# A change to a kernel

A Trainium2 kernel in raw Bass. Each change is traced through the code before it is run; then its result is given, and at the end why.

## The inputs

From the reference program:

~~~python
D_MODEL = 1024
BATCH = 1
SEQ = 512
DEPTH = 1
CHUNK = 64
N_MEM = 256
MIX_WIDTH = D_MODEL
M_WIDTH = MIX_WIDTH // 2
M_HEADS = 4
M_HDIM = M_WIDTH // M_HEADS
M_CONV = 4
F_BIAS_LO = 3.0
F_BIAS_HI = 6.0
R_WIDTH = MIX_WIDTH - M_WIDTH
R_HDIM = 64
R_HEADS = R_WIDTH // R_HDIM
R_DECAY_LORA = 64
R_AAA_LORA = 64
R_GATE_LORA = 160
DECAY_SCALE = math.exp(-0.5)
X_HEADS = 4
X_HDIM = D_MODEL // X_HEADS
D_FF = 2816
FFN_CONV = 3
NORM_EPS = 1e-6
GN_EPS = 64e-5
M_COLS = 4 * M_WIDTH + 2 * M_HEADS
R_COLS = 3 * R_WIDTH + R_DECAY_LORA + R_AAA_LORA + R_GATE_LORA
IN_COLS = M_COLS + R_COLS
MEM_LEN = 256
ROPE_THETA = 500000.0
EPS = 1e-6
NEG = -1e30
Q_BLOCK = 128
N_BRANCH = 3
BRANCH_WIDTH = 512
A_HEADS = 8
A_HEAD_DIM = 64
A_ROT = A_HEAD_DIM // 4
IDX_HEADS = 8
IDX_DIM = 64
IDX_ROT = IDX_DIM // 4
TOPK_MAX = 256
B_HEADS = 8
B_NOPE = 64
B_ROPE = 32
B_VDIM = 64
B_QK = B_NOPE + B_ROPE
B_Q_RANK = 384
B_KV_RANK = 256
M_HEAD_DIM = 128
_drawn_inputs = setup_inputs
def setup_inputs(seed=0):
    out = dict(first_inputs(seed))
    for name, value in second_inputs(seed + 1).items():
        if name != "x":
            out[name + "_2"] = value
    return out
def setup_inputs(seed=0):
    import zlib
    import numpy as np
    out = dict(_drawn_inputs(seed))
    spreads = {}
    factors = {'norm_mix': 2.811,
     'm_conv_b': 7.819,
     'm_norm_g': 6.73,
     'r_a0': 3.293,
     'r_kk': 8.0,
     'r_gn_g': 7.506,
     'r_gn_b': 6.72,
     'norm_x': 8.0,
     'norm_mem': 8.0,
     'norm_ffn': 3.866,
     'f_conv_b': 5.644,
     'norm_final': 2.756,
     'g_norm_2': 7.951,
     'g_qn_a_2': 8.0,
     'g_kn_a_2': 8.0,
     'g_cq_2': 8.0,
     'g_ckv_2': 8.0,
     'g_qn_b_2': 8.0,
     'g_kn_b_2': 8.0,
     'g_mem_2': 8.0,
     'g_qn_m_2': 8.0,
     'g_kn_m_2': 8.0}
    for name, (base, spread) in spreads.items():
        noise = np.random.default_rng([zlib.crc32(name.encode()), seed]).standard_normal(out[name].shape)
        drawn = base * np.exp(spread * noise) if base else spread * noise
        out[name] = __import__('jax').numpy.asarray(drawn.astype(out[name].dtype))
    for name, factor in factors.items():
        out[name] = (out[name] * factor).astype(out[name].dtype)
    return out
~~~

## The kernel

This version passes the check below. Parts that the changes do not touch are left out, as marked.

~~~python
import math
from collections import namedtuple
from contextlib import ExitStack, contextmanager
import numpy as np
import concourse.bass as bass
from concourse import mybir
F32 = mybir.dt.float32
F32R = mybir.dt.float32r
I32 = mybir.dt.int32
ALU = mybir.AluOpType
ACT = mybir.ActivationFunctionType
AX = mybir.AxisListType.X
P = 128
S = 512
# ... lines 15 to 17 left out
MEM = 256
# ... lines 19 to 51 left out
def padded(blocks, before=0):
# ... lines 53 to 55 left out
def weight_plan():
    plan = []
    def feats(name, mat, col, width, rows=D, step=P):
        for c in range(0, width, step):
            plan.append((name, feature_tile(mat, col + c, min(step, width - c), rows)))
    def toks(name, mat, col, rows=D, width=512):
# ... lines 62 to 69 left out
    for name in MIXER_FILLS:
        part, i = name[0], int(name[1])
        if part == "o":
            feats("m_o", "w_in", 3 * MW + i * P, P)
        else:
            feats("r_rkv", "w_in", M_COLS + "rkv".index(part) * RW + i * P, P)
# ... lines 76 to 126 left out
def vector_table(inputs):
    cols = []
    def put(name, vec, size=P, start=0):
        vec = np.asarray(vec).reshape(-1)
        VECTORS[name] = len(cols)
        for r in range(0, len(vec), size):
            c = np.zeros(P, np.float32)
            part = vec[r:r + size]
            c[start:start + len(part)] = part
# ... lines 136 to 206 left out
    def ge(self, n):
        return self.sem, self.base + n
    def all(self):
        return self.sem, self.base + self.total
class Kernel:
# ... lines 212 to 249 left out
    def const(self, name, rows=P):
# ... lines 251 to 267 left out
    def split_high(self, act, upto):
        while self.split_h < min(len(self.plan), upto):
# ... lines 270 to 273 left out
            self.nc.scalar.copy(self.parts[:, t % PARTS, 0, 0:w], self.ring[:, t % SLOTS, 0:w]).then_inc(self.high_ready, 1)
# ... lines 275 to 311 left out
    def emit(k, pe, t0, bank, arriving=None):
# ... lines 313 to 325 left out
    def __init__(self, name, emit, engine, take, tiles=1, then=None):
        self.name, self.emit, self.engine, self.take, self.tiles, self.then = name, emit, engine, take, tiles, then
def project(k, jobs, arriving=None, before=None, after=None, banks=8, beside=None, beside_at=None, first_act=None):
    taken = {"act": k.counter("bank_taken_act"), "dve": k.counter("bank_taken_dve")}
# ... lines 330 to 335 left out
    with k.stage() as block:
# ... lines 337 to 344 left out
        def _(pe):
            if arriving:
                arriving.pe(pe)
            for i, (job, (t0, t1)) in enumerate(zip(jobs, slots)):
                assert all(k.plan[t][0] == job.name for t in range(t0, t1))
                if beside and i == beside_at[1]:
                    pe.wait_ge(*taken[jobs[beside.nt - 1].engine].ge(nth[beside.nt - 1]))
                    beside.pe_sums(pe)
                if beside and i == beside_at[2]:
                    if i > 4:
                        pe.wait_ge(*taken[jobs[4].engine].ge(nth[4]))
# ... lines 356 to 358 left out
                if i >= banks:
                    pe.wait_ge(*taken[jobs[i - banks].engine].ge(nth[i - banks]))
                job.emit(k, pe, t0, k.banks[i % banks], None if i else arriving)
        def take_out(eng, name):
            chain = Chain(eng, k.counter(f"{name}_step"))
            for i, (job, (t0, t1)) in enumerate(zip(jobs, slots)):
                if name == "act":
                    if beside and i in beside_at:
                        (beside.act_squares, beside.act_roots, beside.act_parts)[beside_at.index(i)](eng)
                    k.split_high(eng, t1 + LEAD)
                if job.engine == name:
                    eng.wait_ge(k.tile_used, t1)
                    job.take(eng, chain, k.banks[i % banks]).then_inc(*taken[name].inc())
                for j in ([i - 1] if i else []) + ([i] if i == len(jobs) - 1 else []):
                    if name == "act" and jobs[j].then:
                        eng.wait_ge(*taken[jobs[j].engine].ge(nth[j]))
                        jobs[j].then(eng)
        @block.scalar
        def _(act):
            if arriving:
                if slots[0][0]:
                    k.split_high(act, slots[0][0] + LEAD)
                arriving.act(act)
            if first_act:
                first_act(act)
            take_out(act, "act")
        @block.vector
        def _(dve):
            if arriving:
                arriving.dve(dve)
            take_out(dve, "dve")
            if beside:
                beside.dve(dve)
        @block.gpsimd
        def _(pool):
            if arriving:
                if slots[0][0]:
                    k.split_low(pool, slots[0][0] + LEAD)
                arriving.pool(pool)
            if beside:
                k.split_low(pool, slots[beside_at[0]][0] + LEAD)
                beside.pool_squares(pool)
                k.split_low(pool, slots[beside_at[2]][0] + LEAD)
                beside.pool_parts(pool)
            k.split_low(pool, k.used + LEAD)
class Background:
    def __init__(self, k, jobs):
        self.k, self.jobs, self.first = k, jobs, k.used
        self.pe_at = self.act_at = 0
        self.alone = len(jobs)
# ... lines 409 to 415 stand in the diff
            i, kt = divmod(at, DT)
            t = self.first + i
            if kt == 0:
                assert k.plan[t][0] == self.jobs[i][0]
                pe.wait_ge(*k.tile_ready(t))
                before = [j for j in range(i) if self.bank(j) == self.bank(i)]
                if before:
                    pe.wait_ge(k.background_taken, self.taken + before[-1] + 1)
            hi, lo = k.slot(t)
            cols = slice(kt * P, (kt + 1) * P)
            last = product(k, k.banks[self.bank(i)], Halves(hi[:, cols], lo[:, cols]), k.h[:, kt, :], kt == 0, kt == DT - 1)
            self.pe_at = at + 1
            if kt == DT - 1:
                last.then_inc(k.tile_used, 1)
                k.used += 1
    def take(self, act, i):
        act.wait_ge(self.k.tile_used, self.first + i + 1)
        self.k.nc.scalar.copy(self.jobs[i][1], self.k.banks[self.bank(i)]).then_inc(self.k.background_taken, 1)
    def act(self, act, steps):
        for at in range(self.act_at, min(self.act_at + steps, DT * len(self.jobs))):
            i, kt = divmod(at, DT)
            if kt == 0:
                if i:
                    self.take(act, i - 1)
                self.k.split_high(act, self.first + i + 1 + LEAD)
            self.act_at = at + 1
    def finish(self, gating):
        k, rest = self.k, DT * len(self.jobs)
        self.alone = -(-self.pe_at // DT)
        with k.stage() as block:
            @block.tensor
            def _(pe):
                self.pe(pe, rest)
            @block.scalar
            def _(act):
                self.act(act, max(0, gating.tiles * DT + 1 - self.act_at))
                act.wait_ge(k.background_taken, self.taken + gating.tiles)
                gating.act_gated(act)
                self.act(act, rest)
                self.take(act, len(self.jobs) - 1)
            @block.vector
            def _(dve):
                gating.dve(dve)
            @block.gpsimd
            def _(pool):
# ... lines 461 to 502 left out
class Norms:
# ... lines 504 to 525 left out
        for i, (g, first, last, src, dst, rows, gain) in enumerate(self.tiles):
# ... lines 527 to 536 left out
        G = self.named
# ... lines 538 to 548 left out
        k, nc, G, n, nt, per, tiles = self.k, self.k.nc, self.named, self.n, self.nt, self.per, self.tiles
        for i, (g, first, last, src, dst, rows, gain) in enumerate(tiles):
# ... lines 551 to 563 left out
        k, nc, G, n, nt, per, tiles = self.k, self.k.nc, self.named, self.n, self.nt, self.per, self.tiles
# ... lines 565 to 568 left out
    def act_wide(self, act, begin, end):
        k, nc, G, n, nt, per, tiles = self.k, self.k.nc, self.named, self.n, self.nt, self.per, self.tiles
        for g in range(self.plain + begin, self.plain + end):
# ... lines 572 to 575 left out
            for h in range(per):
                last = nc.scalar.copy(self.wide[:, m % self.W, :, h * RHD:(h + 1) * RHD] if per == 2 else self.wide[:, m % self.W, :, 0:rows],
                                      self.st[:, :, g * per + h:g * per + h + 1].to_broadcast([P, nt, RHD if per == 2 else rows]))
            last.then_inc(*G("wide_ready").inc())
    def act_parts(self, act):
        k, nc, G, n, nt, per, tiles = self.k, self.k.nc, self.named, self.n, self.nt, self.per, self.tiles
        if self.split:
            for i, (g, first, last, src, dst, rows, gain) in enumerate(tiles):
                act.wait_ge(*G("whole_ready").ge(i + 1))
                nc.scalar.copy(dst.hi, self.whole[0:rows, i % self.N, :]).then_inc(*G("norm_high").inc())
# ... lines 586 to 591 left out
        k, nc, G, n, nt, per, tiles = self.k, self.k.nc, self.named, self.n, self.nt, self.per, self.tiles
        for i, (g, first, last, src, dst, rows, gain) in enumerate(tiles):
# ... lines 594 to 601 left out
        k, nc, G, n, nt, per, tiles = self.k, self.k.nc, self.named, self.n, self.nt, self.per, self.tiles
# ... lines 603 to 613 left out
        k, nc, G, n, nt, per, tiles = self.k, self.k.nc, self.named, self.n, self.nt, self.per, self.tiles
# ... lines 615 to 618 left out
        for i, (g, first, last, src, dst, rows, gain) in enumerate(tiles):
# ... lines 620 to 638 left out
        k, nc, G = self.k, self.k.nc, self.named
# ... lines 640 to 647 left out
        k, nc, G, n, nt, per, tiles = self.k, self.k.nc, self.named, self.n, self.nt, self.per, self.tiles
# ... lines 649 to 664 left out
        k, nc, G, n, nt, per, tiles = self.k, self.k.nc, self.named, self.n, self.nt, self.per, self.tiles
# ... lines 666 to 682 left out
        k, nc, G, n, nt, per, tiles = self.k, self.k.nc, self.named, self.n, self.nt, self.per, self.tiles
# ... lines 684 to 699 left out
        k, nc, G, per = self.k, self.k.nc, self.named, self.per
# ... lines 701 to 707 left out
        k, nc, G, n, nt, per, tiles = self.k, self.k.nc, self.named, self.n, self.nt, self.per, self.tiles
# ... lines 709 to 754 left out
def head_norms(k, items, n=S, room=None, beside=None, kept=None):
    norm_stage(k, [(size, [(x, x, rows, k.vec(gain))]) for x, rows, per, size, gain in items], n, items[0][2], room, beside, kept)
# ... lines 757 to 767 left out
class Gating:
    def __init__(self, k, y, z, sg, dst, tiles):
        self.k, self.y, self.z, self.sg, self.dst, self.tiles = k, y, z, sg, dst, tiles
    def act_gated(self, act):
        G = self.k.counter
        for t in range(self.tiles):
            self.k.nc.scalar.activation(self.z[:, t, :], self.z[:, t, :], ACT.Silu).then_inc(*G("silu_ready").inc())
        for t in range(self.tiles):
            act.wait_ge(*G("gated_ready").ge(t + 1))
            self.k.nc.scalar.copy(self.dst.hi[:, t, :], self.z[:, t, :]).then_inc(*G("high_made").inc())
    def act_gates(self, act):
        G = self.k.counter
# ... lines 780 to 790 left out
class Splitting:
# ... lines 792 to 799 left out
    def act(self, act):
        for t in range(self.tiles):
            self.k.nc.scalar.copy(self.dst.hi[:, t, :], self.src[:, t, :]).then_inc(*self.k.counter("high_made").inc())
# ... lines 803 to 810 left out
    def __init__(self, name, x, bank, engine, take, n=S, ktiles=DT):
        self.name, self.x, self.engine, self.do_take, self.n, self.ktiles = name, x, engine, take, n, ktiles
        self.tiles, self.banks = -(-ktiles // 8), [bank]
# ... lines 814 to 821 left out
class TokenFill:
    def __init__(self, name, x, tokens, banks, dst, ktiles=DT, width=512):
        self.name, self.x, self.banks, self.dst, self.ktiles, self.width = name, x, banks, dst, ktiles, width
        self.engine, self.nt, self.per = "act", tokens // P, SLOT // width
# ... lines 826 to 834 left out
    def take(self, k, eng, chain):
        for t in range(self.nt):
            ins = k.nc.scalar.copy(self.dst[:, t, :], k.banks[self.banks[t]][:, 0:self.width])
        return ins
class Fill:
# ... lines 840 to 847 left out
    def taken(self, j):
        return self.counters[self.jobs[j].engine].ge(sum(job.engine == self.jobs[j].engine for job in self.jobs[:j + 1]))
    def pe(self, pe, steps):
        k = self.k
        for j, i in self.plan[self.at_pe:self.at_pe + steps]:
            job = self.jobs[j]
            t, ends = self.first[j] + job.steps[i][0], job.steps[i][1]
            if i == 0:
                before = {self.jobs[b].engine: b for b in range(j) if set(self.jobs[b].banks) & set(job.banks)}
                for b in before.values():
                    pe.wait_ge(*self.taken(b))
# ... lines 859 to 923 left out
def mlstm(k, h_in, arriving, qk, v, o, rkv, wa, gd, lora, lora_g, pairs, rooms, core, raw):
    nc, G, y = k.nc, k.counter, k.y
# ... lines 926 to 942 left out
        bank = FILLS[i % 2]
# ... lines 944 to 962 left out
    arrived = lambda pair, part: fill.taken(names.index(f"{part}{pair.p}"))
# ... lines 964 to 1000 left out
    def take_top(act, h):
# ... lines 1002 to 1004 left out
        nc.scalar.copy(topb[:], k.banks[SPREAD]).then_inc(*G("spread_taken").inc())
    def take_low(act, h):
# ... lines 1007 to 1009 left out
        nc.scalar.copy(lowb[:], k.banks[SPREAD]).then_inc(*G("spread_taken").inc())
# ... lines 1011 to 1018 left out
    def norm_functions(act, h, step):
        if step == 0:
# ... lines 1021 to 1023 left out
            nc.scalar.copy(hm[:], k.banks[NUM]).then_inc(*G("hidden_ready").inc())
# ... lines 1025 to 1045 left out
    def norm_end(dve, chain, h):
        chain(nc.vector.scalar_tensor_tensor(out=hm[:], in0=hm[:], scalar=k.vec("m_norm_g", h), in1=rs, op0=ALU.mult, op1=ALU.mult))
        dve.wait_ge(*fill.taken(names.index(f"o{h}")))
# ... lines 1049 to 1066 left out
    with k.stage() as block:
# ... lines 1068 to 1080 left out
        def _(pe):
# ... lines 1082 to 1089 left out
            pe.wait_ge(*fill.taken(VALUES))
# ... lines 1091 to 1124 left out
            pe.wait_ge(*fill.taken(LAST - 1))
# ... lines 1126 to 1130 left out
            pe.wait_ge(*fill.taken(LAST))
# ... lines 1132 to 1144 left out
        def _(act):
            chain = Chain(act, G("act_step"))
            arriving.act(act)
            for t in range(2 * MH + 1):
                fill.split(act, t)
                if t:
                    act.wait_ge(*fill.taken(t - 1))
# ... lines 1152 to 1161 left out
            act.wait_ge(*fill.taken(WA))
# ... lines 1163 to 1198 left out
            act.wait_ge(*fill.taken(LAST))
# ... lines 1200 to 1272 left out
def shifted(k, dve, chain, bank, dst, mu, tile, rows=P, at=0):
# ... lines 1274 to 1286 left out
        k, nc, G, p = self.k, self.k.nc, self.k.counter, self.p
# ... lines 1288 to 1302 left out
        k, nc, G, p = self.k, self.k.nc, self.k.counter, self.p
# ... lines 1304 to 1308 left out
        k, nc, G, p = self.k, self.k.nc, self.k.counter, self.p
# ... lines 1310 to 1327 left out
        k, nc, G, p = self.k, self.k.nc, self.k.counter, self.p
# ... lines 1329 to 1367 left out
        k, nc, G, p = self.k, self.k.nc, self.k.counter, self.p
# ... lines 1369 to 1383 left out
class Lane:
    def __init__(self, k, ctx, lane):
# ... lines 1386 to 1390 left out
        self.part = [self.wu[:, e].rearrange("p u (e t) -> p e u t", e=2) for e in range(2)]
# ... lines 1392 to 1406 left out
def rwkv_core(k, pairs, lanes, step_T, gain, gd):
    nc, G, ident = k.nc, k.counter, k.const("ident")
# ... lines 1409 to 1454 left out
    def pe_cx(pe, g, lane, i):
# ... lines 1456 to 1458 left out
        for e in range(2):
            for u in range(ST):
                for c in range(2):
                    last = nc.tensor.matmul(lane.units[lane.cx][HALF[c], e, u, :], quad(lane.part[i % 2], c, e, u),
# ... lines 1463 to 1471 left out
        for bank, left, right in ((lane.new, lane.invT, lane.tmp), (lane.newT, lane.tmp, lane.invT)):
# ... lines 1473 to 1512 left out
    def act_turned(act, g, nth, parts):
        lane = lanes[nth]
        C = lane.count
        for i in parts:
            act.wait_ge(*C("turned_ready").ge(4 * g + i + 1))
            bank = lane.pairs[lane.banks(g).turned[i]]
            if i == 0:
                act_in = bank.rearrange("p u (e t) -> p e u t", e=2)
                nc.scalar.copy(lane.az[:, :, :, 0:CH], act_in).then_inc(*C("turned_taken").inc())
            else:
                nc.scalar.copy(lane.turned[:, i - 1], bank).then_inc(*C("turned_taken").inc())
    def act_z(act, g, nth):
# ... lines 1525 to 1527 left out
        nc.scalar.copy(lane.az[:, :, :, CH:P], lane.units[lane.banks(g).z]).then_inc(*C("z_taken").inc())
    def act_cx(act, g, lane, i):
        C = lane.count
        act.wait_ge(*C("cx_ready").ge(len(LEVELS) * g + i + 1))
        nc.scalar.copy(lane.tmp[:], lane.units[lane.cx]).then_inc(*C("cx_taken").inc())
# ... lines 1533 to 1537 left out
    def act_parts(act, g, lane, own):
        C = lane.count
        y = k.y[:, 4 + own.p, :].rearrange("p (u c t) -> p u c t", u=ST, c=2)
        for c in range(2):
            act.wait_ge(*C("query_added").ge(2 * g + c + 1))
            nc.scalar.copy(y[:, :, c, :], lane.units[lane.out_banks[0][c]][:, 1]).then_inc(*C("part_copied").inc())
# ... lines 1544 to 1588 left out
    def pool_level(pool, g, lane, i):
# ... lines 1590 to 1592 left out
        nc.gpsimd.tensor_tensor(lane.part[i % 2], lane.lbk[:, :, 0], over(k.const(f"level{LEVELS[i]}"), 2, ST),
# ... lines 1594 to 1656 left out
def rwkv_outputs(k, ctx, state, step_T, gain, rkv, decay, gd, lora_g, raw):
    nc, G = k.nc, k.counter
    half = [slice(0, CH), slice(CH, P)]
    bank = [b[:, 0:PAIRS * CH].rearrange("p (q v) -> p q v", q=PAIRS) for b in k.banks]
# ... lines 1661 to 1666 left out
    fill = Fill(k, [FeatureFill("x_k", mem, 6 + t % 2, "act", lambda e, c, b, t=t: nc.scalar.copy(k.x_key[:, t, :], b), MEM)
# ... lines 1668 to 1684 left out
    def act_gate(act, p):
        act.wait_ge(*G("gate_ready").ge(p + 1))
        nc.scalar.copy(gate[p], k.banks[6 + p % 2]).then_inc(*G("gate_taken").inc())
# ... lines 1688 to 1779 left out
        def _(pool):
            norm.pool_squares(pool)
            norm.pool_parts(pool)
            k.split_low(pool, k.used + LEAD)
def add_to_x(k, name, x, ktiles=DT, tiles=1, arriving=None, before=None, after=None):
    nc = k.nc
    project(k, [Job(name, feature_major(x, ktiles), "dve", lambda e, c, b, m=m: nc.vector.tensor_tensor(
        k.x[:, m, :], k.x[:, m, :], b, ALU.add), tiles) for m in range(DT)], arriving, before, after)
class Unit:
    def __init__(self, pairs, keys, value, width, out, row=0, mask=None, scale=None):
        self.scale = scale
        self.pairs, self.keys, self.value, self.width, self.out, self.row, self.mask = (
            pairs, keys, value, width, out, row, mask)
def attend(k, units, scale, background=Idle(), pace=0):
    nc, G = k.nc, k.counter
    n = len(units)
    scored, maxed, expd, scaled = G("score_ready"), G("max_ready"), G("exp_ready"), G("prob_ready")
    turned, copied, summed, taken = G("turned_ready"), G("turned_taken"), G("sum_ready"), G("out_taken")
    NS, NB = 4, 3
    TURN, SUM = 3, 4
    with ExitStack() as ctx:
        s = k.sbuf(ctx, k.fresh("scores"), [P, NS, S])
        pT = k.sbuf(ctx, k.fresh("probT"), [P, 2, max(un.keys for un in units) // P, S])
        small = k.sbuf(ctx, k.fresh("row_stats"), [P, NS, 4])
        with k.stage() as block:
            @block.tensor
            def _(pe):
                for i in range(n + SUM):
                    if i < n:
                        un = units[i]
                        if i >= NB:
                            pe.wait_ge(*expd.ge(i - NB + 1))
                        for j, (q, key) in enumerate(un.pairs):
                            last = nc.tensor.matmul(k.banks[i % NB][:, 0:un.keys], q, key, start=(j == 0),
                                                    stop=(j == len(un.pairs) - 1))
                        last.then_inc(*scored.inc())
                        background.pe(pe, pace)
                    if 0 <= i - TURN < n:
                        m, un = i - TURN, units[i - TURN]
                        pe.wait_ge(*scaled.ge(m + 1))
                        if m >= 2:
                            pe.wait_ge(*copied.ge(m - 1))
                        for c in range(0, un.keys, P):
                            last = nc.tensor.transpose(k.banks[3 + m % 2][:, c:c + P], s[:, m % NS, c:c + P], k.const("ident"))
                        last.then_inc(*turned.inc())
# ... lines 1825 to 1838 stand in the diff
            def _(dve):
                chain = Chain(dve, G("dve_step"))
                for i in range(n + 1):
                    if i < n:
                        un = units[i]
                        st = small[:, i % NS, :]
                        dve.wait_ge(*scored.ge(i + 1))
                        src = k.banks[i % NB][:, 0:un.keys]
                        if un.mask is not None:
                            if i >= NS:
                                dve.wait_ge(*turned.ge(i - NS + 1))
                            chain(nc.vector.scalar_tensor_tensor(out=s[:, i % NS, 0:un.keys], in0=src,
                                                                 scalar=scale if un.scale is None else un.scale,
                                                                 in1=un.mask, op0=ALU.mult, op1=ALU.add))
                            nc.vector.tensor_reduce(st[:, 1:2], s[:, i % NS, 0:un.keys], AX, ALU.max,
                                                    negate=True).then_inc(*maxed.inc())
                        else:
                            chain(nc.vector.tensor_reduce(st[:, 0:1], src, AX, ALU.max))
                            nc.vector.tensor_scalar(st[:, 1:2], st[:, 0:1], -scale, None, ALU.mult).then_inc(*maxed.inc())
                    if i:
                        m, un = i - 1, units[i - 1]
                        st = small[:, m % NS, :]
                        dve.wait_ge(*expd.ge(m + 1))
                        chain(nc.vector.reciprocal(st[:, 3:4], st[:, 2:3]))
                        nc.vector.tensor_scalar(s[:, m % NS, 0:un.keys], s[:, m % NS, 0:un.keys], st[:, 3:4], None,
                                                ALU.mult).then_inc(*scaled.inc())
            @block.scalar
            def _(act):
                for i in range(n + SUM):
                    if i < n:
                        un = units[i]
                        act.wait_ge(*maxed.ge(i + 1))
                        if i >= NS:
                            act.wait_ge(*turned.ge(i - NS + 1))
                        src = s[:, i % NS, 0:un.keys] if un.mask is not None else k.banks[i % NB][:, 0:un.keys]
                        nc.scalar.activation(s[:, i % NS, 0:un.keys], src, ACT.Exp, bias=small[:, i % NS, 1:2],
                                             scale=1.0 if un.mask is not None else scale,
                                             accum_out=small[:, i % NS, 2:3]).then_inc(*expd.inc())
                        background.act(act, pace)
                    if 0 <= i - TURN < n:
                        m, un = i - TURN, units[i - TURN]
                        h, t = m // ST, m % ST
                        act.wait_ge(*turned.ge(m + 1))
                        if h >= 2:
                            act.wait_ge(*summed.ge(h - 1))
                        nc.scalar.copy(pT[:, h % 2, 0:un.keys // P, t * P:(t + 1) * P],
                                       k.banks[3 + m % 2][:, 0:un.keys].rearrange("p (c q) -> p c q", q=P)).then_inc(*copied.inc())
                    if 0 <= i - SUM and (i - SUM) % ST == ST - 1:
# ... lines 1887 to 1893 stand in the diff
                k.split_low(pool, k.split_h)
            @block.sync
            def _(sp):
                k.prefetch_split(sp)
class LateNorm:
    def __init__(self, k, h, gain, root, squares, total, bank):
        self.k, self.h, self.gain, self.root, self.squares, self.total, self.bank = k, h, gain, root, squares, total, bank
    def act_tile(self, act, m, free=None):
        k, nc, G = self.k, self.k.nc, self.k.counter
        act.wait_ge(*G("added").ge(m + 1))
        nc.scalar.mul(self.h.hi[:, m, :], k.x[:, m, :], k.vec(self.gain, m)).then_inc(*G("h_high").inc())
        if m == 0 and free:
            act.wait_ge(*free)
        if m >= 3:
            act.wait_ge(*G("squares_added").ge(m - 2))
        nc.scalar.activation(self.squares[:, m % 2, :] if m else self.total, k.x[:, m, :], ACT.Square).then_inc(*G("squared").inc())
    def act_root(self, act):
        k, G = self.k, self.k.counter
        act.wait_ge(*G("summed").ge(1))
        k.nc.scalar.activation(self.root, k.banks[self.bank], ACT.Sqrt, bias=k.vec("eps"), scale=1.0 / D).then_inc(*G("rooted").inc())
    def dve_tile(self, dve, m):
        k, nc, G = self.k, self.k.nc, self.k.counter
        dve.wait_ge(*G("h_high").ge(m + 1))
        nc.vector.scalar_tensor_tensor(out=self.h.lo[:, m, :], in0=k.x[:, m, :], scalar=k.vec(self.gain, m),
                                       in1=self.h.hi[:, m, :].bitcast(F32), op0=ALU.mult, op1=ALU.subtract).then_inc(*G("h_low").inc())
        if m:
            dve.wait_ge(*G("squared").ge(m + 1))
            if m > 1:
                dve.wait_ge(*G("squares_added").ge(m - 1))
            nc.vector.tensor_tensor(self.total, self.total, self.squares[:, m % 2, :], ALU.add).then_inc(*G("squares_added").inc())
    def dve_root(self, dve, chain):
        dve.wait_ge(*self.k.counter("rooted").ge(1))
        chain(self.k.nc.vector.reciprocal(self.root, self.root))
    def pe_sum(self, pe):
        k, G = self.k, self.k.counter
        pe.wait_ge(*G("squares_added").ge(DT - 1))
        k.nc.tensor.matmul(k.banks[self.bank], k.const("ones"), self.total, start=True, stop=True).then_inc(*G("summed").inc())
def queries(k, ctx, yh, h, q):
    nc, G = k.nc, k.counter
    late = LateNorm(k, h, "norm_x", *(k.sbuf(ctx, f"x_{name}", shape)[:] for name, shape in (
        ("root", [P, S]), ("squares", [P, 2, S]), ("total", [P, S]))), 7)
    split = Splitting(k, k.y, yh, DT)
    add_first, first = k.used, k.used + DT
    k.used += 2 * DT
    assert all(k.plan[t][0] == "w_out" for t in range(add_first, first))
# ... lines 1939 to 1988 left out
def memory_attention(k, x_ctx, y_ctx):
    nc = k.nc
    with ExitStack() as ctx:
        h = halves(k, ctx, k.fresh("h"), [P, DT, S], high=True)
        o_ctx = ctx.enter_context(ExitStack())
        key, value = k.x_key, k.x_value
        with ExitStack() as q_ctx:
# ... lines 1996 to 2000 left out
            for head in range(XH):
                for t in range(ST):
                    tok = slice(t * P, (t + 1) * P)
                    units.append(Unit([(q[:, 2 * head + j, tok], key[:, 2 * head + j, :]) for j in range(2)], MEM,
                                      [lambda c, head=head, j=j: value[:, c, (2 * head + j) * P:(2 * head + j + 1) * P] for j in range(2)],
# ... lines 2006 to 2029 left out
def add_and_glu(k, o, oh, h, act_t, gate, raw, root, start):
    nc, G = k.nc, k.counter
# ... lines 2032 to 2067 left out
    with k.stage() as block:
        @block.sync
        def _(sp):
            k.prefetch(sp, in_first + 2)
            for half, landed in enumerate(k.x_spilled):
                part = slice(half * DT // 2, (half + 1) * DT // 2)
                sp.wait_ge(*G("normed").ge((half + 1) * DT // 2))
                sp.dma_start(k.x_spill[:, part, :], k.x[:, part, :]).then_inc(landed[0], 16)
# ... lines 2076 to 2154 left out
        def high(act, f):
            act.wait_ge(*G("value_taken").ge(f + 1))
            nc.scalar.copy(act_t.hi[:, f, :], gate[:, f % GATES, :]).then_inc(*G("act_high").inc())
        @block.scalar
        def _(act):
# ... lines 2160 to 2191 left out
            for half in range(2):
                nc.scalar.copy(start.ki[half * AHD:(half + 1) * AHD, :], small[0:AHD, :])
            nc.scalar.copy(start.wiT[:], small[AHD:AHD + AH, :])
            nc.scalar.copy(k.rope_key, small[P - BROPE:P, :])
# ... lines 2196 to 2218 left out
        self.count, self.before = count, before
    def ge(self, n):
        return self.count.ge(self.before + n)
# ... lines 2222 to 2228 left out
        last = product(k, bank, Halves(hi[:, cols], lo[:, cols]), x[:, kt, :], kt == 0, kt == DT - 1)
    last.then_inc(k.tile_used, 1)
class RopeTables:
# ... lines 2232 to 2237 left out
    def dve(self, dve):
        k, nc, G, cos = self.k, self.k.nc, self.k.counter, self.cos
# ... lines 2240 to 2252 left out
        for part in (c1, c2, c3):
            chain(nc.vector.scalar_tensor_tensor(out=cos, in0=turns, scalar=-part, in1=cos, op0=ALU.mult, op1=ALU.add))
# ... lines 2255 to 2258 left out
        k, nc, G = self.k, self.k.nc, self.k.counter
# ... lines 2260 to 2278 left out
class SecondNorm:
# ... lines 2280 to 2286 left out
        k, nc, G = self.k, self.k.nc, self.k.counter
# ... lines 2288 to 2295 left out
        k, nc, G = self.k, self.k.nc, self.k.counter
# ... lines 2297 to 2306 left out
        k, G = self.k, self.k.counter
        pe.wait_ge(*G("squares_added").ge(DT - 1 + 2 * (DT - 1)))
        for total, bank in zip(self.totals, banks):
            k.nc.tensor.matmul(k.banks[bank], k.const("ones"), total, start=True, stop=True).then_inc(*G("summed").inc())
    def act_first_root(self, act, bank):
        k, G = self.k, self.k.counter
        act.wait_ge(*G("summed").ge(2))
        k.nc.scalar.activation(self.root, k.banks[bank], ACT.Sqrt, bias=k.vec("eps"), scale=1.0 / D).then_inc(*G("rooted").inc())
    def act_second_root(self, act):
        k, G = self.k, self.k.counter
# ... lines 2317 to 2319 left out
        k, nc, G = self.k, self.k.nc, self.k.counter
# ... lines 2321 to 2330 left out
        nc, G = self.k.nc, self.k.counter
# ... lines 2332 to 2335 left out
        k, nc, G = self.k, self.k.nc, self.k.counter
# ... lines 2337 to 2342 left out
    def act_whole(self, act, m):
        nc, G = self.k.nc, self.k.counter
        act.wait_ge(*G("whole_ready").ge(m + 1))
        nc.scalar.copy(self.start.h.hi[:, m, :], self.whole[:, m % 4, :]).then_inc(*G("norm_high").inc())
    def ready(self, m):
        G = self.k.counter
        return G("norm_low").ge((m + 1) // 2) if m % 2 else G("low_dve").ge(m // 2 + 1)
    def dve_low(self, dve, m):
        nc, G = self.k.nc, self.k.counter
# ... lines 2352 to 2355 left out
        nc, G = self.k.nc, self.k.counter
# ... lines 2357 to 2359 left out
def rotate_tiles(k, items, background, gained, gain, room):
    nc, G = k.nc, k.counter
    all_rows, plain_matrix, plain_cos = items[0][1:4]
    gained_cos, gained_matrix = room[0:all_rows, 7, :], room[0:all_rows, 6, 0:all_rows]
    items = [(x, r, gained_matrix, gained_cos, sin) if i < gained else (x, r, m, c, sin)
             for i, (x, r, m, c, sin) in enumerate(items)]
    with ExitStack() as ctx:
        tmp = k.sbuf(ctx, k.fresh("turned_half"), [P, 3, S])
        with k.stage() as block:
            @block.tensor
            def _(pe):
                pe.wait_ge(*G("gains_ready").ge(1))
                for i, (x, rows, matrix, cos, sin) in enumerate(items):
                    if i >= 4:
                        pe.wait_ge(*G("sin_taken").ge(i - 3))
                    nc.tensor.matmul(k.banks[i % 4][0:rows, :], matrix, x, start=True, stop=True).then_inc(*G("swapped").inc())
                    background.pe(pe, 1)
            @block.vector
            def _(dve):
                nc.vector.tensor_scalar(gained_matrix, plain_matrix, k.vec(gain, 0, all_rows), None, ALU.mult).then_inc(*G("gains_ready").inc())
                nc.vector.tensor_scalar(gained_cos, plain_cos, k.vec(gain, 0, all_rows), None, ALU.mult).then_inc(*G("gains_ready").inc())
                for i in range(len(items) + 1):
                    if i < len(items):
                        x, rows, matrix, cos, sin = items[i]
                        dve.wait_ge(*G("swapped").ge(i + 1))
                        if i >= 3:
                            dve.wait_ge(*G("rotated").ge(i - 2))
                        nc.vector.tensor_tensor(tmp[0:rows, i % 3, :], k.banks[i % 4][0:rows, :], sin,
                                                ALU.mult).then_inc(*G("sin_taken").inc())
                    if i:
                        x, rows, matrix, cos, sin = items[i - 1]
                        dve.wait_ge(*G("sin_taken").ge(i))
                        dve.wait_ge(*G("cos_ready").ge(i))
                        nc.vector.tensor_tensor(x, x, tmp[0:rows, (i - 1) % 3, :], ALU.add).then_inc(*G("rotated").inc())
            @block.scalar
            def _(act):
                background.act(act, len(items))
            @block.gpsimd
            def _(pool):
                pool.wait_ge(*G("gains_ready").ge(2))
                for i, (x, rows, matrix, cos, sin) in enumerate(items):
# ... lines 2401 to 2406 left out
def select_keys(k, qk, qi, ki, wi, wiT, v, chosen, cos, sin, y, sg, gained_matrix, q_scale, background, fill):
    nc, G = k.nc, k.counter
    norms_ctx = ExitStack()
    with norms_ctx, ExitStack() as ctx:
# ... lines 2411 to 2415 left out
        items = [(x, matrix, cos) for x in (ki[:], *(qi[:, t, :] for t in range(4)))]
        items += [(qk[:, t, :], gained_matrix, gained_cos) for t in range(4)] + [(qk[:, t, :], matrix, cos) for t in range(4, 8)]
# ... lines 2418 to 2420 left out
        def pe_rotate(pe, i):
            x, m, c = items[i]
            pe.wait_ge(*G("sin_taken").ge(i + 1))
            if i >= 3:
                pe.wait_ge(*G("rotated").ge(i - 2))
# ... lines 2426 to 2429 left out
        def act_rotate(act, i):
            act.wait_ge(*G("swapped").ge(i + 1))
            nc.scalar.copy(items[i][0], k.banks[4 + i % 3]).then_inc(*G("rotated").inc())
        def dve_rotate(dve, i):
            if i >= 2:
                dve.wait_ge(*G("swapped").ge(i - 1))
            nc.vector.tensor_tensor(by_sin[:, i % 2, :], items[i][0], sin, ALU.mult).then_inc(*G("sin_taken").inc())
        def pool_rotate(pool, i):
# ... lines 2438 to 2443 left out
            nc.gpsimd.tensor_tensor(by_cos[:, i % 2, :], items[i][0], items[i][2], ALU.mult).then_inc(*G("cos_ready").inc())
# ... lines 2445 to 2452 left out
                                 start=True, stop=True).then_inc(*G("dots_ready").inc())
        def act_dots(act, t):
            keys = (t + 1) * P
            for h in range(AH):
                i = (t - 1) * AH + h
                act.wait_ge(*G("dots_ready").ge(i + 1))
                if i >= 3:
                    act.wait_ge(*G("dots_added").ge(i - 2))
                nc.scalar.activation(r[:, i % 3, 0:keys], k.banks[i % DOTS][:, 0:keys], ACT.Relu,
                                     scale=AHD ** -0.5).then_inc(*G("relu_ready").inc())
        def dve_dots(dve, t):
            keys = (t + 1) * P
            acc = chosen[:, t, 0:keys]
            for h in range(AH):
                i = (t - 1) * AH + h
                dve.wait_ge(*G("relu_ready").ge(i + 1))
                w = wi[:, t, h:h + 1]
                if h == 0:
                    ins = nc.vector.tensor_scalar(acc, r[:, i % 3, 0:keys], w, None, ALU.mult)
                else:
                    dve.wait_ge(*G("dots_added").ge(i))
                    ins = nc.vector.scalar_tensor_tensor(out=acc, in0=r[:, i % 3, 0:keys], scalar=w, in1=acc,
                                                         op0=ALU.mult, op1=ALU.add)
                ins.then_inc(*G("dots_added").inc())
            dve.wait_ge(*G("dots_added").ge(t * AH))
            nc.vector.tensor_tensor(acc, acc, k.const("causal")[:, S - keys:S], ALU.add).then_inc(*G(f"chosen_step_{t}").inc())
        with k.stage() as block:
            @block.tensor
            def _(pe):
                for t in range(ST):
                    last = nc.tensor.matmul(k.banks[3][:, t * AH:(t + 1) * AH], wiT[:, t * P:(t + 1) * P],
                                            k.const("ident", AH)[:, 0:AH], start=True, stop=True)
                last.then_inc(*G("rows_spread").inc())
                for i in range(FIRST):
                    pe_rotate(pe, i)
                pe.wait_ge(*G("turned_taken").ge(1))
                norms.pe_sums(pe)
                pe.wait_ge(*G("rotated").ge(FIRST))
                pe_dots(pe, 1)
                norms.pe_means(pe)
                pe_dots(pe, 2)
                pe_dots(pe, 3)
                norms.pe_turns(pe)
                pe.wait_ge(*G("relu_ready").ge((ST - 1) * AH))
                pe.wait_ge(*G("normed").ge(4))
                for i in range(FIRST, len(items)):
                    fill.pe(pe, 4)
                    pe_rotate(pe, i)
                background.pe(pe, CHOOSE_STEPS)
            @block.scalar
            def _(act):
                norms.act_squares(act, None, 0, 4)
                for i in range(FIRST):
                    act_rotate(act, i)
                norms.act_squares(act, None, 4)
                act_dots(act, 1)
                norms.act_root(act)
                act_dots(act, 2)
                norms.act_wide(act, 0, 2)
                act_dots(act, 3)
                norms.act_wide(act, 2, 4)
                for i in range(FIRST, len(items)):
                    fill.act(act, 4)
                    act_rotate(act, i)
                fill.end_act(act)
                background.act(act, CHOOSE_STEPS)
            @block.vector
            def _(dve):
                chain = Chain(dve, G("dve_step"))
                chosen_step = [G(f"chosen_step_{t}") for t in range(ST)]
                for i in range(2):
                    dve_rotate(dve, i)
                dve.wait_ge(*G("rows_spread").ge(1))
                nc.vector.tensor_copy(wi.rearrange("p t h -> p (t h)"), k.banks[3][:, 0:ST * AH]).then_inc(*G("turned_taken").inc())
                dve.wait_ge(*G("turned_taken").ge(1))
                chain(nc.vector.tensor_scalar(wi, wi, AH ** -0.5, None, ALU.mult))
                chain(nc.vector.tensor_copy(chosen[:, 0, 0:P], k.const("causal")[:, S - P:S]))
                nc.vector.tensor_scalar(gained_matrix, matrix, k.vec("g_qn_a_2"), None, ALU.mult).then_inc(*G("gains_ready").inc())
                nc.vector.tensor_scalar(gained_cos, cos, k.vec("g_qn_a_2"), None, ALU.mult).then_inc(*G("gains_ready").inc())
                for i in range(2, FIRST):
                    dve_rotate(dve, i)
                norms.dve_means(dve)
                dve_dots(dve, 1)
                norms.dve_rstd(dve)
                dve_dots(dve, 2)
                dve_dots(dve, 3)
                norms.dve_parts(dve, 0, 4)
                def step(t, ins):
                    ins.then_inc(*chosen_step[t].inc())
                accs = [(t, chosen[:, t, 0:(t + 1) * P]) for t in range(ST - 1, 0, -1)]
                for r8 in range(TOPK // 8):
                    for t, acc in accs:
                        dve.wait_ge(*chosen_step[t].ge(2 * r8 + 1))
                        step(t, nc.vector.max(out=top[:, t], in_=acc))
                    for t, acc in accs:
                        dve.wait_ge(*chosen_step[t].ge(2 * r8 + 2))
                        step(t, nc.vector.match_replace(out=acc, in_to_replace=top[:, t], in_values=acc, imm_value=CHOSEN))
                    if FIRST + r8 < len(items):
# ... lines 2551 to 2557 left out
            def _(pool):
# ... lines 2559 to 2561 left out
                for i in range(FIRST, len(items)):
# ... lines 2563 to 2572 left out
def close_branch(k, n, y, z, sg, merged, background, before=None):
# ... lines 2574 to 2598 left out
        G = self.k.counter
        return G("norm_low").ge((i + 1) // 2) if i % 2 else G("low_dve").ge(i // 2 + 1)
def close_sparse(k, y, z, sg, merged, background, latent):
    nc, G = k.nc, k.counter
    c, ch, key, v, q = latent.c, latent.ch, latent.key, latent.v, k.x
    yh = Halves(*(k.over(f"a_gated_{part}", [P, 4, S], F32R, "x", i * 4 * S * 4) for i, part in enumerate(("hi", "lo"))))
# ... lines 2605 to 2625 left out
    with k.stage() as block:
# ... lines 2627 to 2667 left out
        def _(act):
# ... lines 2669 to 2676 left out
            def high(i):
                act.wait_ge(*G("whole_ready").ge(i + 1))
                nc.scalar.copy(ch.hi[:, i, :], whole[i % 4]).then_inc(*G("norm_high").inc())
# ... lines 2680 to 2700 left out
            for h in range(BH):
                k.split_high(act, uq + h + 1 + LEAD)
                act.wait_ge(k.tile_used, uq + h + 1)
                nc.scalar.copy(q[0:BQK, h, :], bank(DT + h)[0:BQK, :]).then_inc(*G("bank_taken_act").inc())
            for pair in range(BH // 2):
# ... lines 2706 to 2710 left out
                nc.scalar.copy(key[0:BNOPE, 2 * pair, :], b[0:BNOPE, :])
                nc.scalar.copy(key[0:BNOPE, 2 * pair + 1, :], b[BNOPE:P, :]).then_inc(*G("bank_taken_act").inc())
            k.split_high(act, uv + LEAD)
            for t in range(ST):
# ... lines 2715 to 2718 left out
                nc.scalar.copy(v[:, t, :], bank(DT + BH + BH // 2 + t)).then_inc(*G("bank_taken_act").inc())
# ... lines 2720 to 2831 left out
        close_branch(k, 1, y, z, sg, merged, background, before=lambda sp: k.load_small(sp, k.memory_rows, k.mem2T))
def memory_branch(k, merged):
    nc = k.nc
    with ExitStack() as ctx:
        y, z, sg = k.sbuf(ctx, "m2_y", [P, 4, S]), k.sbuf(ctx, "m2_z", [P, 4, S]), k.sbuf(ctx, "m2_gate", [P, DT, S])
        with ExitStack() as at_ctx:
            key = k.sbuf(at_ctx, "m2_k", [P, 4, MEM])
            value = k.sbuf(at_ctx, "m2_v", [P, MEM // P, 512])
            q = k.sbuf(at_ctx, "m2_q", [P, 4, S])
            with ExitStack() as mem_ctx:
                mem, mem_norm = normed_memory(k, mem_ctx, k.memory_rows, "g_mem_2")
                project(k, [Job("m2_q", feature_major(k.h), "act",
                                lambda e, c, b, t=t: nc.scalar.copy(q[:, t, :], b)) for t in range(4)],
                        beside=mem_norm, beside_at=(0, 2, 3))
                project(k, [Job("m2_k", feature_major(mem, n=MEM), "act",
                                lambda e, c, b, t=t: nc.scalar.copy(key[:, t, :], b[:, 0:MEM])) for t in range(4)])
                project_tokens(k, "m2_v", mem, MEM, lambda act, t, b: nc.scalar.copy(value[:, t, :], b),
# ... lines 2849 to 2853 left out
            for h in range(4):
                for t in range(ST):
                    tok = slice(t * P, (t + 1) * P)
                    units.append(Unit([(q[:, h, tok], key[:, h, :])], MEM,
                                      [lambda c, h=h: value[:, c, h * P:(h + 1) * P]], P, y[:, h, :]))
# ... lines 2859 to 2880 left out
def build(nc, weights, vectors, constants, xT, memT, mem2T, lora, positions, out, plan, const_at, n_vec):
    with ExitStack() as ctx:
# ... lines 2883 to 2889 left out
        psum = ctx.enter_context(nc.psum_tensor("banks", [P, 8, 512], F32))
        k.psum = psum
        k.banks = [psum[:, b, :] for b in range(8)]
        k.landed = [ctx.enter_context(nc.semaphore(f"slot{i}_landed")) for i in range(SLOTS)]
        k.high_ready = ctx.enter_context(nc.semaphore("high_ready"))
        k.low_ready = ctx.enter_context(nc.semaphore("low_ready"))
# ... lines 2896 to 2905 left out
        def load_inputs(sp):
            for half, sem in enumerate(x_landed):
                part = slice(half * DT // 2, (half + 1) * DT // 2)
                sp.dma_start(k.x[:, part, :], xT[:, part, :]).then_inc(sem, 16)
# ... lines 2910 to 2923 left out
def kernel(**inputs):
# ... lines 2925 to 2933 left out
        for mat, row, rows, col, cols in blocks:
# ... lines 2935 to 2950 left out
    args = [nc.dram_tensor(n, a.shape, mybir.dt.from_np(a.dtype), kind="ExternalInput").ap() for n, a in arrays.items()]
# ... lines 2952 to 2956 left out
~~~

## The check

Each version is built for the chip and then run in the instruction-level simulator with its race detector on. The run must end, and the outputs must be finite and agree with the reference within bounds. A version can fail by a data race, a semaphore race, a deadlock, NaN or inf, wrong values, a read of memory that it has not written, or a refusal by the build. The simulator fills memory that was never written with NaN and refuses most reads of bytes that still belong to an earlier tile.

## Change 1, to the kernel above

~~~diff
--- before.py
+++ after.py
@@ -409,7 +409,7 @@
         self.taken = k.taken_in_background
         k.taken_in_background += len(jobs)
     def bank(self, i):
-        return (i - self.alone) % 7 if i >= self.alone else 7
+        return (i - self.alone) % 6 if i >= self.alone else 6 + i % 2
     def pe(self, pe, steps):
         k = self.k
         for at in range(self.pe_at, min(self.pe_at + steps, DT * len(self.jobs))):
@@ -1825,14 +1825,13 @@
                     if 0 <= i - SUM and (i - SUM) % ST == ST - 1:
                         m, h, un = i - SUM, (i - SUM) // ST, units[i - SUM]
                         pe.wait_ge(*copied.ge(m + 1))
-                        heads = 2 // len(un.value)
-                        if h >= heads:
-                            pe.wait_ge(*taken.ge(h - heads + 1))
+                        if h:
+                            pe.wait_ge(*taken.ge(h))
                         rows = slice(un.row, un.row + un.width)
                         for part, value in enumerate(un.value):
                             for c in range(un.keys // P):
                                 q0 = 0 if un.mask is None else c * P
-                                last = nc.tensor.matmul(k.banks[5 + (h % 2 if heads == 2 else part)][rows, q0:S], value(c),
+                                last = nc.tensor.matmul(k.banks[5 + part][rows, q0:S], value(c),
                                                         pT[:, h % 2, c, q0:S], start=(c == 0), stop=(c == un.keys // P - 1))
                         last.then_inc(*summed.inc())
             @block.vector
@@ -1887,7 +1886,7 @@
                         h, un = (i - SUM) // ST, units[i - SUM]
                         act.wait_ge(*summed.ge(h + 1))
                         rows = slice(un.row, un.row + un.width)
-                        nc.scalar.copy(un.out, k.banks[5 + h % 2][rows, :] if len(un.value) == 1 else
+                        nc.scalar.copy(un.out, k.banks[5][rows, :] if len(un.value) == 1 else
                                        k.psum[:, 5:7, :]).then_inc(*taken.inc())
             @block.gpsimd
             def _(pool):
~~~

### Trace

1. Hunks in order.
 - `Background.bank`: jobs with `i < alone` move from bank 7 to banks 6 and 7 by parity. Jobs with `i >= alone` rotate over 0..5 instead of 0..6.
 - `attend`, PE: the sum waits `taken.ge(h)` for every h >= 1, and writes `5 + part`. The two-bank rotation for one-value units is gone.
 - `attend`, ACT: a one-value unit is copied from bank 5. A two-value unit still takes `psum[:, 5:7, :]`.

2. One-value sums in `attend`.
 - Scores use banks 0..2 and transposes 3 and 4. Sums use 5, and the background 6 and 7.
 - h=0: no wait, PE writes 5, ACT waits `summed.ge(1)`, copies 5 and increments `taken` to 1.
 - h=1: PE waits `taken.ge(1)`, then writes 5. A middle h=3 waits 3, and the last h=7 waits 7.
 - ACT reads the bank that PE wrote, and each overwrite follows the copy.
 - Can the tighter wait close a cycle? At h=1 PE sits at i=4+7=11. ACT's copy of head 0 is at its own i=7 and needs `summed.ge(1)`, which PE issued at i=7. No cycle.

3. Two-value sums.
 - The old code had `heads = 1`, so its wait was `taken.ge(h)` for h >= 1 and its banks were 5 and 6. The new lines give the same.
 - A `Background` running beside such an `attend` would meet it in bank 6. `memory_attention` has two values per unit, but its call is left out, and the default is `Idle()`. Open, with no printed collision.

4. Background self-ordering.
 - Job 0 gets bank 6, job 1 gets 7. Job 2 gets 6, with `before=[0]`, and waits `taken+1`. Job 3 waits `taken+2`.
 - ACT's `take(i-1)` comes at step `i*DT` and reads `self.bank(i-1)`, the same function. Copies are in job order, so the count identifies the job.
 - Could `alone` change a job's bank half-way? `alone = ceil(pe_at/DT)` keeps every started job below `alone`, so a partial job stays in 6 or 7.
 - In `finish`, the first six new jobs take 0..5 and the seventh waits on the first. `before` covers all of these. Sound within the class.

5. Who else uses bank 6 while a background runs? `rotate_tiles` writes `k.banks[i % 4]`, so 0..3: no contact. `select_keys` also calls `background.pe(pe, CHOOSE_STEPS)`, in one stage with the rotations. There `act_rotate` reads `k.banks[4 + i % 3]`, which is banks 4, 5 and 6. Bank 7 was outside that set; bank 6 is inside it.

6. The last trips in `select_keys`. `items` has 1+4+4+4 = 13 entries.
 - i=10 uses bank 5, i=11 uses bank 6 and i=12 uses bank 4.
 - PE at i=11 waits `rotated.ge(9)`, then fills bank 6 and raises `swapped` to 12.
 - PE at i=12 waits `sin_taken.ge(13)` and `rotated.ge(10)`. The latter covers items 0..9 only.
 - PE then enters `background.pe`. If this is the object's first use, job 0 goes to bank 6 and `before` is empty, so the only wait is `tile_ready(t)`.
 - ACT's copy of item 11 from bank 6 raises `rotated` to 12. Does PE wait for 12? No printed line does.

7. Indirect orders.
 - `sin_taken` 13 comes from `dve_rotate(12)`, which waits `swapped.ge(11)`, a PE count and not ACT's copy.
 - `tile_ready` may depend on ACT's `split_high`. The background's own split comes after all `act_rotate` calls, but it asks for `first + 1 + LEAD`; earlier splits run LEAD ahead, so tile `first` may be split before. The value of LEAD, the body of `tile_ready` and the fill's job list are left out.
 - `fill.pe(pe, 4)` before i=12 could wait on an ACT take placed after `act_rotate(11)`. That depends on unseen job lengths.
 - Issue order on PE does not hold back ACT's read. The Trainium skill's PSUM page says that a TensorE write beside another engine's read of one bank and quadrant is a collision that the chip does not arbitrate. The long top-k loop on DVE makes ACT's copy early in practice, but that is timing, not an order.

8. Weighing. The `attend` edits and the job-to-job waits close. The riskiest access is the background's first `start` matmul into bank 6 after the last rotation, against ACT's copy of item 11. The printed waits stop at `rotated.ge(10)` where 12 is needed. A hidden wait could close it; failing that, the forecast is an unordered PE write and ACT read of PSUM bank 6, reported by the race detector.

Verdict before the run: it fails with a data race (chance of passing: 27 in 100).

### Result

The version failed with a data race.

~~~text
PsumBankConflict: PSUM bank conflict (core 0): PE WRITE(banks) and the earlier Activation READ(banks) both use PSUM bank 6, partitions 0-31, and nothing orders them: the earlier instruction is Activation instruction #583 and engine PE is only synchronized with Activation instructions through #582.
Prior Instruction I-10587 : ACT TensorCopy wait:S[swapped]>=12 out=[dt.float32@x_52_set+3072:[[4096, 128], [1, 512]]] in=[dt.float32@banks_set+3072:[[4096, 128], [1, 512]]]  update:S[rotated]++1
Current Instruction I-10341 :  PE Matmult wait:S[low_ready]>=157 out=[dt.float32@banks_set+3072:[[4096, 128], [1, 512]]] in=[dt.float32r@h_8_hi_6322_set:[[4096, 128], [1, 512]], dt.float32r@parts_53_set:[[8192, 128], [1, 128]]] start_tensor_calc=True stop_tensor_calc=False tile_size=(128, 128) tile_position=(0, 0) 
~~~

## Trying a fix

Steps 5, 6 and 8 found it: Activation #583, waiting `swapped` 12, is `act_rotate(11)` reading bank 6; PE's Matmult is the background's first write, synchronized only through #582. PE must wait for that copy before `background.pe(pe, CHOOSE_STEPS)`, which leaves both background banks in place.

~~~diff
--- before.py
+++ after.py
@@ -2498,4 +2498,5 @@
                     fill.pe(pe, 4)
                     pe_rotate(pe, i)
+                pe.wait_ge(*G("rotated").ge(len(items)))
                 background.pe(pe, CHOOSE_STEPS)
             @block.scalar
~~~

ACT raises `rotated` once per item, so 13 covers the copy of item 11 from bank 6. PE has issued the swap of item 12 before it waits, and ACT's background steps come after its rotations, so no printed cycle appears. The remaining risk is a left-out stage that uses bank 6 while a background job is unfinished there, which this first fault may have hidden. A pass is more likely than not. Chance of passing: 73 in 100.

The patched version passed the check.

The run confirms that waiting for ACT's rotation copies removes the reported conflict and that no other fault shows in this check; the patched version was not run on a chip. The patch cures the fault with slightly more order than needed: by the printed lines a count of 12 suffices for bank 6, while `ge(len(items))` also waits for item 12's copy from bank 4. That gives up the overlap of this last copy with the background's first matmuls. Every line of the change stays.

## Why change 1 failed

The deciding rule is in the Trainium skill's PSUM page: two engines may not touch one bank and quadrant at the same time, and an overlap there raises `PSUM_COLLISION` and can return wrong data. How often these two overlap was not run. Before the change the weak wait was harmless, because early background jobs used bank 7, outside the rotations' 4, 5 and 6.

The trace in hindsight. The forecast was right, for the real cause. Steps 5 and 6 decided it. Step 7 left open whether the unseen `fill` waits or `tile_ready` ordered the copy; the message settles that they did not, since PE was ordered one instruction short of it. Step 7 rested on left-out lines (LEAD, `tile_ready`, the fill's jobs). Step 3's doubt about two-value units beside a `Background` rested on a left-out call; the patched version keeps both bank choices and passes the check, so no such conflict was reported there.

To carry over. When work that outlives its stage is moved to another PSUM bank, list every stage in which it runs or stays unfinished, and check that each use of that bank by another engine there is ordered against it, the last read included: a rotation's reuse wait by itself leaves the last few reads uncovered.
